# A change to a kernel

A Trainium2 kernel in raw Bass. Each change is traced through the code before it is run; then its result is given, and at the end why.

## The inputs

From the reference program:

~~~python
D_MODEL = 1024
BATCH = 1
SEQ = 128
DEPTH = 2
DEC_BATCH = 1
DEC_SEQ = 128
PAST_LEN = 128
F32 = jnp.float32
GRID_W = 64
HEAD_DIM = 64
HEADS_PER_GROUP = D_MODEL // (4 * HEAD_DIM)
MIX_WIDTH = 4 * HEADS_PER_GROUP * HEAD_DIM
WIN_HEADS = HEADS_PER_GROUP
WIN_KV_HEADS = WIN_HEADS // 2
WINDOW = 128
BLOCK = 128
DIFF_HEADS = HEADS_PER_GROUP
DIFF_HALF = HEAD_DIM // 2
MLA_HEADS = HEADS_PER_GROUP
MLA_Q_RANK = 3 * D_MODEL // 16
MLA_KV_RANK = D_MODEL // 8
MLA_NOPE = HEAD_DIM
MLA_ROPE = HEAD_DIM // 2
MLA_VDIM = HEAD_DIM
NA_HEADS = HEADS_PER_GROUP
NA_ROWS = 8
NA_COLS = 16
D_FF = ((8 * D_MODEL // 3 + 127) // 128) * 128
N_EXPERTS = 8
TOP_K = 2
D_FF_EXPERT = 7 * D_MODEL // 2
ROPE_THETA = 10000.0
EPS = 1e-6
NEG_INF = -1e30
DENSE_KEY_LIMIT = 2048
Q_BLOCK = 128
IN_WIDTH = sum(IN_SIZES)
kernel_name = 'hybrid_diffusion_parallel_heads_step'
~~~

The reference program's inputs, by name, type and shape:

~~~text
x_prompt: float32 [1, 128, 1024]
x_sample: float32 [1, 128, 1024]
cache_win_k: float32 [1, 2, 2, 128, 64]
cache_win_v: float32 [1, 2, 2, 128, 64]
cache_diff_k: float32 [1, 2, 4, 128, 64]
cache_diff_v: float32 [1, 2, 4, 128, 64]
cache_mla_ckv: float32 [1, 2, 128, 128]
cache_mla_kpe: float32 [1, 2, 128, 32]
cache_na_k: float32 [1, 2, 4, 128, 64]
cache_na_v: float32 [1, 2, 4, 128, 64]
c: float32 [1, 1024]
c_ctx: float32 [1024]
w_ada: float32 [2, 1024, 6144]
b_ada: float32 [2, 6144]
norm_mix_pre: float32 [2, 1024]
norm_mix_post: float32 [2, 1024]
norm_ffn_pre: float32 [2, 1024]
norm_ffn_post: float32 [2, 1024]
w_in: float32 [2, 1024, 2400]
w_o: float32 [2, 1024, 1024]
win_sink: float32 [2, 4]
diff_lq1: float32 [2, 32]
diff_lk1: float32 [2, 32]
diff_lq2: float32 [2, 32]
diff_lk2: float32 [2, 32]
diff_subln: float32 [2, 64]
mla_q_norm: float32 [2, 192]
mla_kv_norm: float32 [2, 128]
mla_wuq: float32 [2, 192, 384]
mla_wukv: float32 [2, 128, 512]
na_rpb: float32 [2, 4, 15, 31]
ffn_w_gate: float32 [1, 1024, 2816]
ffn_w_up: float32 [1, 1024, 2816]
ffn_w_down: float32 [1, 2816, 1024]
moe_router: float32 [1, 1024, 8]
moe_w_gate: float32 [1, 8, 1024, 3584]
moe_w_up: float32 [1, 8, 1024, 3584]
moe_w_down: float32 [1, 8, 3584, 1024]
~~~

## The kernel

This version passes the check below. Parts that the changes do not touch are left out, as marked.

~~~python
import math
from contextlib import ExitStack
import numpy as np
import concourse.bass as bass
from concourse import mybir
F32 = mybir.dt.float32
F32R = mybir.dt.float32r
I32 = mybir.dt.int32
ALU = mybir.AluOpType
ACT = mybir.ActivationFunctionType
AX = mybir.AxisListType.X
P = 128
D = 1024
KT = D // P
# ... lines 15 to 19 left out
RPB_R, RPB_C = 15, 31
IN_W = 2400
FF = 2816
NE = 8
FE = 3584
QR = 192
UNIT = 2048
NRAW = 6
NSPL = 3
WIN_N = 480
NWIN = IN_W // WIN_N
NFF = FF // 256
NJ = FE // 512
CAP = P
QA, KA, VA, QB, KB, VB, CQ, CKV, KPE, QD, KD, VD = 0, 256, 384, 512, 768, 1024, 1280, 1472, 1600, 1632, 1888, 2144
C_ID, C_UP, C_ONE, C_IOTA, C_ANTI, C_MASK = 0, 128, 256, 384, 512, 640
C_COS64, C_SIN64, C_COS32, C_SIN32, C_REV8, C_NEGH, C_SEL = 768, 832, 896, 928, 960, 968, 970
# ... lines 37 to 41 left out
K_WK, K_DK, K_NK, K_CKV, K_KPE, K_N = 0, 128, 384, 640, 768, 800
V_W, V_D, V_N, V_ALL = 0, 128, 384, 640
R_SINK, R_LAM, R_SUB, R_QN, R_KVN, R_N = 0, 4, 132, 196, 388, 516
# ... lines 45 to 50 left out
SCALE = {"A": HD ** -0.5, "B0": 32 ** -0.5, "B1": 32 ** -0.5, "D": HD ** -0.5, "C": 96 ** -0.5}
# ... lines 52 to 78 left out
    ffn = [("ffn", 0, n) for n in range(3 * NFF)]
    def ada(l, *ns):
        return [("ada", l, n) for n in ns]
# ... lines 82 to 96 left out
ADA = [u for u in STREAM if u[0] == "ada"]
SPLIT = [u for u in STREAM if u[0] != "ada"]
# ... lines 99 to 117 stand in the diff
            return p
# ... lines 119 to 123 left out
def win_u(l, j):
    return SPLIT.index(("win", l, 0)) + 2 * j
def wo_u(l, j):
    return SPLIT.index(("wo", l, 0)) + 2 * j
def y0_count(l, which, j=0):
    return 3 if which else 3 * l + j + 1
def y1_end(l, which, j=0):
    return FFN_U + 3 * NFF if which else wo_u(l, j) + 2
def sq_count(l, which, s, j=0):
    return 6 * l + 4 * which + (s if which else 2 * j + s) + 1
def bcast_row(src, l, n, parts=P):
    return bass.AP(tensor=src.tensor, offset=l * n, ap=[[0, parts], [1, n]])
def program(nc, ins, outs):
    (x_prompt, x_sample, cwk, cwv, cdk, cdv, cckv, ckpe, cnk, cnv, c_lat, c_ctx, w_ada, b_ada,
     n_mix_pre, n_mix_post, n_ffn_pre, n_ffn_post, w_in, w_o, win_sink, lq1, lk1, lq2, lk2, subln,
     q_norm, kv_norm, wuq_d, wukv_d, rpb, fwg, fwu, fwd, router, mwg, mwu, mwd, consts) = ins
    (y_prompt, y_sample, nwk, nwv, ndk, ndv, nckv, nkpe, nnk, nnv) = outs
    with ExitStack() as ctx:
        def sb(name, shape, dt=F32):
            return ctx.enter_context(nc.sbuf_tensor(name, shape, dt))
        def sem(name):
            return ctx.enter_context(nc.semaphore(name))
# ... lines 146 to 150 left out
        region = sb("region", [P, REGION])
        def region_r(name, o, shape):
# ... lines 153 to 158 stand in the diff
        x_hi_at = nc.sbuf_base
# ... lines 160 to 163 left out
        mrow = sb("mrow", [P, 2, 512])
        mod = sb("mod", [P, DEPTH, 6, KT, 2])
        mtmp = sb("mtmp", [P, KT, 2])
        bcol = sb("bcol", [P, DEPTH, 6, KT])
        gcol = sb("gcol", [P, 4, DEPTH, KT])
        stat = sb("stat", [P, 144])
        par = sb("par", [P, R_N])
        small = sb("small", [P, 256])
        otmp = sb("otmp", [P, 256])
# ... lines 173 to 183 left out
        proj = [region[:, s * IN_W:(s + 1) * IN_W] for s in range(2)]
# ... lines 185 to 191 left out
        kcache = region[:, o3:o3 + K_N]
# ... lines 193 to 197 left out
        hT = [region[:, D * s:D * (s + 1)] for s in range(2)]
        hrow = [region[:, 2048 + D * s:2048 + D * (s + 1)] for s in range(2)]
        sil = region[:, 4096:4608]
        hid = region[:, 4608:5120]
        acc = [region[:, 6144 + D * s:6144 + D * (s + 1)] for s in range(2)]
# ... lines 203 to 207 left out
        rtr = region[:, 9152:9216].rearrange("p (k e) -> p k e", k=KT)
        kp4 = [xn[:, 0, 384:512], xn[:, 1, 0:128], xn[:, 1, 128:256]]
# ... lines 210 to 214 left out
        ps = ctx.enter_context(nc.psum_tensor("ps", [P, 8, 512], F32))
        def ident(n=P):
            return cst[0:n, C_ID:C_ID + n]
        def h_of(l, which):
            return hT if which else hTn
        raw_in = [sem(f"raw_in{i}") for i in range(NRAW)]
        hi_done, lo_done, hi_used, used = sem("hi_done"), sem("lo_done"), sem("unit_hi_used"), sem("unit_used")
        in_cst, in_c, in_g = sem("in_cst"), sem("in_c"), sem("in_g")
        in_x = [sem("in_x0"), sem("in_x1")]
        in_rtr = sem("in_rtr")
        in_layer = [sem("in_layer0"), sem("in_layer1")]
        cond_T, cond_ready = sem("cond_T"), sem("cond_ready")
        col_T = sem("col_T")
# ... lines 228 to 234 stand in the diff
        cnorm = sem("c_norm")
        m_done = sem("moe_done")
        qr_ready = sem("qr_ready")
        prep_mm = [sem("prep_mm0"), sem("prep_mm1")]
# ... lines 239 to 243 left out
        psq, prs, gb, gbs, x_upd = (sem(n) for n in ("post_sq", "post_rstd", "gate_bcast", "gate_bcast_sbuf", "x_updated"))
        f_sil, f_h, f_T, f_hi, f_lo = (sem(n) for n in ("ffn_silu", "ffn_h", "ffn_hT", "ffn_h_hi", "ffn_h_lo"))
        r_mm, r_rowT, r_row, r_diff, r_exp, r_pos, r_ready = (sem(n) for n in ("rt_logits", "rt_rows", "rt_rows_evac", "rt_diff", "rt_exp", "rt_pos", "rt_ready"))
        m_pick, m_gath, m_xhi, m_xlo, m_pw, m_bT, m_back = (sem(n) for n in ("moe_pick", "moe_gather", "moe_x_hi", "moe_x_lo", "moe_pick_w", "moe_back_T", "moe_back"))
        m_sil, m_h, m_T, m_hi, m_lo = (sem(n) for n in ("moe_silu", "moe_h", "moe_hT", "moe_h_hi", "moe_h_lo"))
        m_y0, m_y1, m_c, m_acc = (sem(n) for n in ("moe_y_half0", "moe_y_half1", "moe_comb", "moe_acc"))
        out_ctx = [sem("out_ctx0"), sem("out_ctx1")]
        out_x = sem("out_x")
        pool_step, act_step, dve_step = sem("pool_step"), sem("act_step"), sem("dve_step")
        NOUT = 8 * 16
        N_LAYER = (6 + 2 + 6 + 8 + 4) * 16
        def row_ps(m):
            return ps[:, row_bank(m), :]
        def col_ps(l, k):
            return ps[:, COL_BANK.get((l, k), 1), 0:16]
# ... lines 259 to 296 left out
        def T_bank(l, which, s):
            return 4 * s if l or which else 2 * s
# ... lines 299 to 311 left out
            return ps[:, 4:6, :].rearrange("p a (b k) -> p (a b) k", b=2)
# ... lines 313 to 320 stand in the diff
        def _(sp):
# ... lines 322 to 337 left out
            def ffn_gu(slot, w, f):
                fetch(slot, raw[:, slot, :].rearrange("p (k n) -> p k n", k=KT),
                      w[0, :, bass.ds(256 * f, 256)].rearrange("(k p) n -> p k n", p=P))
            def ffn_d(slot, f):
                fetch(slot, raw[:, slot, :].rearrange("p (t n) -> p t n", t=2),
                      fwd[0, bass.ds(256 * f, 256), :].rearrange("(t p) n -> p t n", p=P))
            def load(r):
                what, l, n = STREAM[r]
                if what == "ada":
                    rows4(r, w_ada[l], 512 * (n % 2), 512, 512 * (n // 2))
                elif what == "win":
                    rows4(r, w_in[l], 512 * (n % 2), WIN_N, WIN_N * (n // 2))
                elif what == "wo":
                    rows4(r, w_o[l], 512 * (n % 2), 512, 512 * (n // 2))
                else:
                    slot_free(r)
                    f, k = (n + 1) // 3, (n + 1) % 3
                    if n < 2:
                        ffn_gu(r % NRAW, (fwg, fwu)[n], 0)
                    elif n == 3 * NFF - 1:
                        ffn_d(r % NRAW, NFF - 1)
                    elif k < 2:
# ... lines 360 to 378 stand in the diff
                      w[0, bass.ds(e, 1), 512 * h:512 * h + 512, bass.ds(512 * j, 512)]
# ... lines 380 to 434 left out
        def _(pool):
            steps = [0]
            def link(i):
                steps[0] += 1
                i.then_inc(pool_step, 1)
                pool.wait_ge(pool_step, steps[0])
# ... lines 441 to 498 left out
            def context_outputs(l):
# ... lines 500 to 505 left out
                pool.dma_start(nckv[0, l], proj[0][:, CKV:CKV + P]).then_inc(out_ctx[l], 16)
            for l in range(DEPTH):
                if l == 0:
                    pool.memset(qz[:, 4:6, :, :, :], 0.0)
# ... lines 510 to 516 stand in the diff
                    pool.wait_ge(csq, n + 1)
# ... lines 518 to 544 left out
        def _(act):
# ... lines 546 to 553 left out
            def split_to(end):
                for u in range(split[0], end):
                    hi(0, u)
                split[0] = max(split[0], end)
            steps = [0]
            def link(i):
                steps[0] += 1
                i.then_inc(act_step, 1)
                act.wait_ge(act_step, steps[0])
            act.wait_ge(in_c, 32)
            act.activation(rows_s, rows_c, ACT.Silu).then_inc(cond_silu, 1)
            def rows(l, k):
                m = SECTIONS.index((l, k))
                if m >= 2:
                    act.wait_ge(col_T, m - 1)
                act.wait_ge(ada_used, ada_end(l, 4 * k + 3))
                act.activation(mrow[:, m % 2, :], row_ps(m), ACT.Copy).then_inc(row_evac, 1)
# ... lines 571 to 577 left out
            def norm_scale(l, which, s):
                q = 4 * l + 2 * which + s
                act.wait_ge(nrs, q + 1)
# ... lines 581 to 590 stand in the diff
# ... lines 591 to 622 left out
            def post_sq(l, which, s):
                q = 4 * l + 2 * which + s
                act.wait_ge(psq, sq_count(l, 1, s) - 1)
                if q < 6:
                    y_done(l, 1, s)
                    src, dst = ps[:, 2 + 2 * s:4 + 2 * s, :], junk.rearrange("p (a b) -> p a b", a=2)
# ... lines 629 to 638 stand in the diff
                    act.activation(sil.rearrange("p (s n) -> p s n", s=2), ps[:, 6:8, 0:256], ACT.Silu).then_inc(f_sil, 1)
                def h_round(f):
                    act.wait_ge(f_T, f + 1)
                    act.activation(h_hi[:, :], ps[:, 0, :], ACT.Copy).then_inc(f_hi, 1)
                def block(t, c, f, begun=False):
                    if not begun:
# ... lines 645 to 662 stand in the diff
                split_to(FFN_U + 3 * NFF)
                split_to(win_u(1, 0) + 1)
                rows(1, 0)
# ... lines 666 to 675 stand in the diff
            def gathered_hi(n):
                act.wait_ge(m_gath, n + 1)
                act.activation(x_hi[:, 0, :].rearrange("p (a b) -> p a b", a=2), ps[:, 4:6, :], ACT.Copy).then_inc(m_xhi, 1)
# ... lines 679 to 730 left out
            for l in range(DEPTH):
                if l == 0:
                    for s in range(2):
                        norm_sq(0, 0, s)
                    for s in range(2):
# ... lines 736 to 775 stand in the diff
# ... lines 776 to 785 left out
                for s in range(2):
                    act.wait_ge(oT, 2 * l + s + 1)
# ... lines 788 to 814 stand in the diff
# ... lines 815 to 821 left out
        def _(dve):
            steps, split = [0], [0]
            def link(i):
                steps[0] += 1
                i.then_inc(dve_step, 1)
                dve.wait_ge(dve_step, steps[0])
# ... lines 828 to 833 left out
            def split_to(end):
                for u in range(split[0], end):
                    lo(0, u)
                split[0] = max(split[0], end)
            def b2(v, n):
                return v.unsqueeze(2).to_broadcast([P, v.shape[1], n])
# ... lines 840 to 850 left out
            def section(l, k):
# ... lines 852 to 862 stand in the diff
                dve.wait_ge(mod_ready, sections[0])
# ... lines 864 to 877 stand in the diff
                    n = slice(512 * h, 512 * h + 512)
                    dve.wait_ge(nhi, 2 * q + h + 1)
                    dve.tensor_sub(x_lo[:, s, n], h_of(l, which)[s][:, n], x_hi[:, s, n]).then_inc(nlo, 1)
# ... lines 881 to 954 left out
            def soft_out(l, i):
# ... lines 956 to 970 left out
                if it == "B1":
# ... lines 972 to 974 left out
                    dve.tensor_reduce(stat[:, st:st + 4], otmp[:, :].rearrange("p (h d) -> p h d", h=4), AX,
                                      ALU.add).then_inc(dsq, 1)
# ... lines 977 to 983 stand in the diff
# ... lines 984 to 991 left out
            def ffn():
# ... lines 993 to 999 left out
                def block(t, c, f, begun=False, middle=None):
                    if not begun:
                        lo(t, c)
                    lo(t, c + 1)
                    h_rest(f)
                    if middle is not None:
# ... lines 1006 to 1020 stand in the diff
                h_rest(NFF - 1)
                section(1, 0)
                split_to(win_u(1, 0) + 2)
            def route():
                R = [rt[:, i, :].rearrange("p (s e) -> p s e", s=2) for i in range(8)]
# ... lines 1026 to 1029 left out
                def first_max(sel, v, m):
                    link(dve.tensor_reduce(m, v, AX, ALU.max))
                    link(dve.tensor_tensor(eq, v, b2(m, NE), ALU.is_equal))
# ... lines 1033 to 1048 stand in the diff
                link(dve.tensor_mul(g2, ex, g1))
# ... lines 1050 to 1052 left out
                link(dve.memset(pos[:, :, :, :], -1.0 - 2 * P))
# ... lines 1054 to 1068 stand in the diff
                    dve.tensor_scalar(pick[:, s, :], iota, pos[:, p, s, bass.ds(e, 1)], None, ALU.is_equal)
# ... lines 1070 to 1133 left out
            for l in range(DEPTH):
                lam_init = 0.8 - 0.6 * math.exp(-0.3 * l)
                if l == 0:
# ... lines 1137 to 1139 left out
                    for s in range(2):
                        dve.wait_ge(nT, 2 * s + 2)
                        last = dve.tensor_tensor(h[s], ps[:, 2 * s:2 * s + 2, :].rearrange("p a (b t) -> p (a b) t", t=P),
                                                 b2(mod[:, 0, 1, :, s], P), ALU.mult)
# ... lines 1144 to 1152 stand in the diff
                    split_to(2)
                else:
# ... lines 1155 to 1160 stand in the diff
                        norm_lo(1, 0, s)
                for j in range(NWIN):
                    split_to(min(win_u(l, j) + 4, win_u(l, NWIN)))
                    dve.wait_ge(used, win_u(l, j) + 2)
# ... lines 1165 to 1190 stand in the diff
                                                    scale=1.0, scalar=0.0, op0=ALU.mult, op1=ALU.add, accum_out=lam[:, i:i + 1])
# ... lines 1192 to 1219 left out
                for s in range(2):
# ... lines 1221 to 1223 left out
                    if s == 0:
                        split_to(wo_u(l, 0) + 3)
# ... lines 1226 to 1232 stand in the diff
                dve.wait_ge(out_ctx[l], NOUT)
# ... lines 1234 to 1239 left out
                if l == 0:
                    norm_lo(l, 1, 1)
# ... lines 1242 to 1247 stand in the diff
            n = dve.value_load(flag[0:1, 0:1], min_val=0, max_val=2 * P)
# ... lines 1249 to 1256 left out
        def _(pe):
# ... lines 1258 to 1302 left out
            def columns(l, k):
                m = SECTIONS.index((l, k))
# ... lines 1305 to 1321 stand in the diff
                    last = pe.transpose(ps[:, T_bank(l, which, s) + k // 4, cols(k % 4, P)], xn[:, s, cols(k, P)], ident())
                    if k % 4 == 3:
                        last.then_inc(nT, 1)
            def norm_ready(l, which, s, h):
# ... lines 1326 to 1339 stand in the diff
            def prep(l, s, k):
# ... lines 1341 to 1493 left out
            def out_projection(l):
                out_T(l, 0)
                for j in range(2):
                    for s in range(2):
# ... lines 1498 to 1504 left out
                                out_T(l, 1)
# ... lines 1506 to 1512 stand in the diff
                    ada(l, n)
            def dense():
                def gate_up(t, c, up):
                    products(t, c, [(ps[:, 6 + s, 256 * up:256 * up + 256], *xcols(s, k), cols(k, 256), k == 0, k == KT - 1)
                                    for s in range(2) for k in range(KT)])
                def hidden_T(f):
                    pe.wait_ge(f_h, f + 1)
                    for s in range(2):
                        for r in range(2):
                            last = pe.transpose(ps[:, 0, cols(2 * s + r, P)], hid[:, 256 * s + P * r:256 * s + P * r + P], ident())
                    last.then_inc(f_T, 1)
                def down(t, c, f, first=False, final=False):
                    pe.wait_ge(f_hi, f + 1)
                    pe.wait_ge(f_lo, f + 1)
                    products(t, c, [(ps[:, 2 + 2 * s + n, :], h_hi[:, 256 * s + P * r:256 * s + P * r + P],
# ... lines 1528 to 1541 stand in the diff
                    for up in range(2):
                        products_of(s, FFN_U + up,
                                    [(ps[:, 6 + s, 256 * up:256 * up + 256], *xcols(s, k), cols(k, 256), k == 0, k == KT - 1)
# ... lines 1545 to 1572 stand in the diff
                pe.wait_ge(f_lo, f + 1)
                for s in range(2):
# ... lines 1575 to 1578 left out
                    if s == 0:
# ... lines 1580 to 1604 stand in the diff
# ... lines 1605 to 1611 left out
                def gate_up(t, c, up):
                    for h in range(2):
                        products(t, c + h, [(ps[:, 6 + up, :], *xcols(0, 4 * h + k), cols(k, 512), h == 0 and k == 0, h == 1 and k == 3)
                                            for k in range(4)])
                def hidden_T(n):
                    pe.wait_ge(m_h, n + 2)
                    for r in range(4):
                        last = pe.transpose(ps[:, 0, cols(r, P)], hid[:, cols(r, P)], ident())
                    last.then_inc(m_T, 1)
                def down(t, c, n, first=False, final=False):
                    pe.wait_ge(m_hi, n + 1)
                    pe.wait_ge(m_lo, n + 1)
                    for h in range(2):
                        products(t, c + h, [(ps[:, 2 + q, :], h_hi[:, cols(2 * h + r, P)], h_lo[:, cols(2 * h + r, P)],
                                             slice(1024 * r + 512 * q, 1024 * r + 512 * q + 512),
                                             first and h == 0 and r == 0, final and h == 1 and r == 1)
                                            for r in range(2) for q in range(2)])
# ... lines 1629 to 1637 left out
                def expert(e, first):
# ... lines 1639 to 1668 left out
                    gather(e + 1)
# ... lines 1670 to 1675 stand in the diff
                expert(0, True)
# ... lines 1677 to 1679 left out
            for l in range(DEPTH):
# ... lines 1681 to 1715 left out
# ... lines 1716 to 1725 stand in the diff
# ... lines 1726 to 1749 left out
~~~

## The check

Each version is built for the chip and then run in the instruction-level simulator with its race detector on. The run must end, and the outputs must be finite and agree with the reference within bounds. A version can fail by a data race, a semaphore race, a deadlock, NaN or inf, wrong values, a read of memory that it has not written, or a refusal by the build. The simulator fills memory that was never written with NaN and refuses most reads of bytes that still belong to an earlier tile.

## Change 1, to the kernel above

~~~diff
--- before.py
+++ after.py
@@ -99,19 +99,21 @@
 AT = {u: r for r, u in enumerate(STREAM)}
 FFN_U = SPLIT.index(("ffn", 0, 0))
 MOE_R, MOE_U = len(STREAM), len(SPLIT)
-FLOOP = 3
-FTAIL = 8 + 6 * (FLOOP - 1)
 SECTIONS = [(l, k) for l in range(DEPTH) for k in (1, 0, 2, 3, 4, 5)]
 ROW_BANK = {(0, 1): 7, (0, 0): 6, (1, 1): 1, (1, 0): 1}
-COL_BANK = {(0, 1): 7, (0, 0): 6}
+COL_BANK = {(0, 1): 7, (0, 0): 6, (1, 5): 3}
 def row_bank(m):
     return ROW_BANK.get(SECTIONS[m], 7)
 def slot(c):
     if c < 9:
         return (c + 2) % 3
-    if c == 9 or c == win_u(1, NWIN) - 1:
+    if c == 9:
         return 0
-    return c % 3 if c < win_u(1, NWIN) else (c + 1) % 3
+    if c == FFN_U + 1:
+        return 3
+    if c <= FFN_U:
+        return c % 3
+    return (c + 2) % 3 if c < win_u(1, NWIN) else -c % 3
 def prev_in_slot(c):
     for p in range(c - 1, c - 7, -1):
         if p >= 0 and slot(p) == slot(c):
@@ -153,6 +155,7 @@
             return nc.alloc_sbuf_tensor_at(name, shape, F32R, offset=region_at + 4 * o)
         y_hi, y_lo = region_r("y_hi", 5120, [P, D]), region_r("y_lo", 9216, [P, D])
         back = region_r("back", 8704, [P, 2, P])
+        w_hi4, w_lo4 = region_r("w_hi4", 2048, [P, UNIT]), region_r("w_lo4", 5120, [P, UNIT])
         cst = sb("cst", [P, C_N])
         x = sb("x", [P, 2, D])
         xn = sb("xn", [P, 2, D])
@@ -228,7 +231,8 @@
         qz_zero, cond_silu, init_T, init_cols = sem("qz_zero"), sem("cond_silu"), sem("init_T"), sem("init_cols")
         ada_used, row_evac, mod_ready = sem("ada_unit_used"), sem("row_evac"), sem("mod_ready")
         win_mm0, y_mm0 = sem("win_s0_done"), sem("y_s0_done")
-        nsq, nrs, nxn, nT, nh, nhi, nlo = (sem(n) for n in ("norm_sq", "norm_rstd", "norm_rows", "norm_T", "norm_h", "norm_hi", "norm_lo"))
+        nsq, nrs, nxn, nT, nhi, nlo = (sem(n) for n in ("norm_sq", "norm_rstd", "norm_rows", "norm_T", "norm_hi", "norm_lo"))
+        nh = [sem("norm_h_half0"), sem("norm_h_half1")]
         win_evac = [sem("win_evac0"), sem("win_evac1")]
         roped, kp4_ready = sem("roped"), [sem("kp4_ready0"), sem("kp4_ready1")]
         csq, crs = sem("c_sq"), sem("c_rstd")
@@ -313,8 +317,12 @@
         def width(u):
             return 4 * WIN_N if u < MOE_U and SPLIT[u][0] == "win" else UNIT
         def split_hi(c, n):
+            if slot(c) == 3:
+                return w_hi4[:, n]
             return w_hi[:, slot(c), n] if slot(c) < 2 else w_hi3[:, n]
         def split_lo(c, n):
+            if slot(c) == 3:
+                return w_lo4[:, n]
             return w_lo[:, slot(c), n] if slot(c) < 2 else w_lo3[:, n]
         block = ctx.enter_context(nc.Block())
         @block.sync
@@ -360,19 +368,7 @@
                         ffn_gu(r % NRAW, (fwg, fwu)[k], f)
                     else:
                         ffn_d(r % NRAW, f - 1)
-            for r in range(AT["ffn", 0, 8]):
-                load(r)
-            with sp.Fori(1, FLOOP) as i:
-                for k in range(2):
-                    for q in range(3):
-                        n = 2 + 3 * k + q
-                        sp.wait_ge(lo_done, 6 * i + (FFN_U + n - NRAW + 1))
-                        slot = AT["ffn", 0, n] % NRAW
-                        if q < 2:
-                            ffn_gu(slot, (fwg, fwu)[q], 2 * i + (k + 1))
-                        else:
-                            ffn_d(slot, 2 * i + k)
-            for r in range(AT["ffn", 0, FTAIL], MOE_R):
+            for r in range(MOE_R):
                 load(r)
             def moe_gu(slot, w, e, j, h):
                 fetch(slot, raw[:, slot, :].rearrange("p (k n) -> p k n", k=4),
@@ -510,7 +506,7 @@
                     for s in range(2):
                         norm_rstd(0, 0, s)
                     layer_loads(0)
-                pool.wait_ge(used, win_u(l, 3) + 1)
+                pool.wait_ge(used, max(c for c in range(win_u(l, 0), win_u(l, NWIN)) if slot(c) == 2) + 1)
                 pool.memset(qz[:, 0:4, :, :, :], 0.0).then_inc(qz_zero, 1)
                 for s in range(2):
                     n = 2 * l + s
@@ -581,10 +577,21 @@
                 for h in range(2):
                     act.activation(xn[:, s, 512 * h:512 * h + 512], x[:, s, 512 * h:512 * h + 512], ACT.Copy,
                                    scale=stat[:, 3 * q + 2:3 * q + 3]).then_inc(nxn, 1)
+            def norm_h(l, which, s):
+                q = 4 * l + 2 * which + s
+                h = h_of(l, which)[s]
+                act.wait_ge(nT, 2 * q + 2)
+                act.wait_ge(mod_ready, SECTIONS.index((l, 3 * which + (0 if which == 0 else 1))) + 1)
+                for k in range(4, KT):
+                    src, scale = ps[:, T_bank(l, which, s) + 1, P * (k - 4):P * (k - 4) + P], mod[:, l, 3 * which + 1, k, s:s + 1]
+                    if q < 2:
+                        src, scale = h[:, P * k:P * k + P], 1.0
+                    last = act.activation(h[:, P * k:P * k + P], src, ACT.Identity, bias=mod[:, l, 3 * which, k, s:s + 1], scale=scale)
+                last.then_inc(nh[1], 1)
             def norm_hi(l, which, s):
                 q = 4 * l + 2 * which + s
                 for h in range(2):
-                    act.wait_ge(nh, 2 * q + h + 1)
+                    act.wait_ge(nh[h], q + 1)
                     act.activation(x_hi[:, s, 512 * h:512 * h + 512], h_of(l, which)[s][:, 512 * h:512 * h + 512],
                                    ACT.Copy).then_inc(nhi, 1)
             def prep(l, k):
@@ -629,10 +636,9 @@
                 else:
                     src, dst = acc[s], junk
                 act.activation(dst, src, ACT.Square, accum_out=stat[:, 24 + 3 * q:25 + 3 * q]).then_inc(psq, 1)
-            def gate_rows(l, which, s, b):
-                q = 4 * l + 2 * which + s
-                act.wait_ge(gb, q + 1)
-                act.activation(xn[:, s, :].rearrange("p (a b) -> p a b", a=2), ps[:, b:b + 2, :], ACT.Copy).then_inc(gbs, 1)
+            def gate_rows(l, which, s, n, b):
+                act.wait_ge(gb, 2 * (4 * l + 2 * which + s) + n + 1)
+                act.activation(xn[:, s, 512 * n:512 * n + 512], ps[:, b, :], ACT.Copy).then_inc(gbs, 1)
             def ffn():
                 def silu(gu_end):
                     act.wait_ge(used, gu_end)
@@ -645,18 +651,13 @@
                         hi(t, c)
                     hi(t, c + 1)
                     h_round(f)
+                    if 1 <= f <= 4:
+                        gate_rows(0, 1, (f - 1) // 2, (f - 1) % 2, 1)
                     hi(t, c + 2)
                     silu(6 * t + c + 2)
-                for s in range(2):
-                    gate_rows(0, 1, s, 2 + 2 * s)
                 silu(FFN_U + 2)
-                for k in range(2):
-                    block(0, FFN_U + 2 + 3 * k, k, begun=k == 0)
-                with act.Fori(1, FLOOP) as i:
-                    for k in range(2):
-                        block(i, FFN_U + 2 + 3 * k, 2 * i + k)
-                for f in range(2 * FLOOP, NFF - 1):
-                    block(0, FFN_U + 2 + 3 * f, f)
+                for f in range(NFF - 1):
+                    block(0, FFN_U + 2 + 3 * f, f, begun=f == 0)
                     if f == 7:
                         rows(1, 1)
                 split[0] = FFN_U + 2 + 3 * (NFF - 1)
@@ -666,10 +667,13 @@
                 h_round(NFF - 1)
                 split_to(win_u(1, 0) + 2)
             def route():
-                act.wait_ge(r_rowT, 1)
-                act.activation(hrow[0].rearrange("p (a b) -> p a b", a=2), ps[:, 0:2, :], ACT.Copy).then_inc(r_row, 1)
                 for s in range(2):
-                    gate_rows(1, 1, s, 2 * s)
+                    act.wait_ge(r_rowT, s + 1)
+                    act.activation(hrow[s].rearrange("p (a b) -> p a b", a=2), ps[:, 4 * s:4 * s + 2, :], ACT.Copy).then_inc(r_row, 1)
+                    if s == 0:
+                        split_to(MOE_U + 3)
+                    for n in range(2):
+                        gate_rows(1, 1, s, n, 6 + n)
                 act.wait_ge(r_diff, 1)
                 act.activation(rt[:, 11, 8:10], rt[:, 11, 6:8], ACT.Exp).then_inc(r_exp, 1)
                 act.activation(rt[:, 9, 0:1], rt[:, 11, 6:7], ACT.Copy).then_inc(m_sil, 1)
@@ -736,40 +740,43 @@
                         norm_scale(0, 0, s)
                     rows(0, 1)
                     rows(0, 0)
-                    norm_hi(0, 0, 0)
-                    split_to(1)
-                    norm_hi(0, 0, 1)
-                    split_to(2)
+                    for s in range(2):
+                        norm_h(0, 0, s)
+                        norm_hi(0, 0, s)
+                        split_to(s + 1)
                 else:
                     for s in range(2):
                         post_sq(0, 1, s)
                     norm_sq(1, 0, 0)
                     norm_scale(1, 0, 0)
                     norm_sq(1, 0, 1)
+                    norm_h(1, 0, 0)
                     norm_hi(1, 0, 0)
                     norm_scale(1, 0, 1)
+                    norm_h(1, 0, 1)
                     norm_hi(1, 0, 1)
                     rows(1, 2)
                     act.wait_ge(out_ctx[0], NOUT)
+                def c_sq(s):
+                    act.wait_ge(win_evac[s], NWIN * l + NWIN - 1)
+                    o, r = 192 * s, 48 + 6 * (2 * l + s)
+                    act.activation(xn[:, 0, o:o + QR], proj[s][:, CQ:CQ + QR], ACT.Square, accum_out=stat[:, r:r + 1])
+                    act.activation(otmp[:, 128 * s:128 * s + P], proj[s][:, CKV:CKV + P], ACT.Square,
+                                   accum_out=stat[:, r + 1:r + 2]).then_inc(csq, 1)
                 for j in range(NWIN):
                     split_to(min(win_u(l, j) + 3, win_u(l, NWIN)))
+                    if j == NWIN - 1:
+                        c_sq(1)
                     act.wait_ge(win_mm0, NWIN * l + j + 1)
                     for dst, src in proj_copies(0, j):
                         last = act.activation(dst, src, ACT.Copy)
                     last.then_inc(win_evac[0], 1)
+                    if j == NWIN - 2:
+                        c_sq(0)
+                        act.activation(kp4[0].rearrange("p (h d) -> p h d", h=4),
+                                       proj[0][:, KPE:KPE + 32].unsqueeze(1).to_broadcast([P, 4, 32]), ACT.Copy).then_inc(kp4_ready[0], 1)
                     split_to(min(win_u(l, j) + 4, win_u(l, NWIN)))
-                def c_sq(s):
-                    act.wait_ge(win_evac[s], NWIN * (l + 1))
-                    o, r = 192 * s, 48 + 6 * (2 * l + s)
-                    act.activation(xn[:, 0, o:o + QR], proj[s][:, CQ:CQ + QR], ACT.Square, accum_out=stat[:, r:r + 1])
-                    act.activation(otmp[:, 128 * s:128 * s + P], proj[s][:, CKV:CKV + P], ACT.Square,
-                                   accum_out=stat[:, r + 1:r + 2]).then_inc(csq, 1)
-                c_sq(0)
-                act.activation(kp4[0].rearrange("p (h d) -> p h d", h=4),
-                               proj[0][:, KPE:KPE + 32].unsqueeze(1).to_broadcast([P, 4, 32]), ACT.Copy).then_inc(kp4_ready[0], 1)
                 for k in range(len(FIRST[0])):
-                    if k == 1:
-                        c_sq(1)
                     prep(l, k)
                 act.wait_ge(lam_s, l + 1)
                 act.activation(lam[:, 2:4], lam[:, 0:2], ACT.Exp).then_inc(lam_e, 1)
@@ -788,27 +795,33 @@
                     act.activation(x_hi[:, s, :].rearrange("p (a b) -> p a b", a=2), o_T(s), ACT.Copy).then_inc(o_hi, 1)
                     if s == 0:
                         split_to(wo_u(l, 0) + 3)
-                gate_rows(l, 0, 0, 0)
+                for n in range(2):
+                    gate_rows(l, 0, 0, n, n)
                 post_half(l, 0, 0)
                 split_to(wo_u(l, 0) + 4)
-                gate_rows(l, 0, 1, 0)
+                for n in range(2):
+                    gate_rows(l, 0, 1, n, n)
                 post_half(l, 1, 0)
-                split_to(wo_u(l, 2) + 1)
+                split_to(wo_u(l, 2) + 2 - l)
                 post_half(l, 0, 1)
                 norm_sq(l, 1, 0)
                 norm_scale(l, 1, 0)
                 post_half(l, 1, 1)
+                norm_h(l, 1, 0)
                 if l == 0:
                     norm_hi(l, 1, 0)
-                split_to(wo_u(l, 2) + 2)
                 norm_sq(l, 1, 1)
+                if l:
+                    rows(l, 5)
                 norm_scale(l, 1, 1)
-                rows(l, 5)
+                if l == 0:
+                    rows(l, 5)
+                norm_h(l, 1, 1)
                 if l == 0:
                     norm_hi(l, 1, 1)
                     split_to(FFN_U + 3)
                     ffn()
-            split_to(MOE_U + 3)
+            split_to(MOE_U + 2)
             route()
             moe(0)
             act.wait_ge(r_ready, 1)
@@ -852,11 +865,15 @@
                 sections[0] += 1
                 assert SECTIONS[sections[0] - 1] == (l, k)
                 dve.wait_ge(col_T, sections[0])
-                src = col_ps(l, k).rearrange("p (k s) -> p k s", s=2)
+                src = col_ps(l, k).rearrange("p (t i s) -> p i t s", i=2, s=2)
+                def col(v):
+                    return v.rearrange("p (i t) -> p i t", i=2).unsqueeze(3).to_broadcast([P, 2, 4, 2])
+                def two(v):
+                    return v.rearrange("p (i t) s -> p i t s", i=2)
                 if k % 3 == 0:
-                    dve.tensor_tensor(mod[:, l, k, :, :], src, b2(bcol[:, l, k, :], 2), ALU.add).then_inc(mod_ready, 1)
+                    dve.tensor_tensor(two(mod[:, l, k, :, :]), src, col(bcol[:, l, k, :]), ALU.add).then_inc(mod_ready, 1)
                 else:
-                    link(dve.tensor_tensor(mtmp[:, :, :], src, b2(bcol[:, l, k, :], 2), ALU.add))
+                    link(dve.tensor_tensor(two(mtmp[:, :, :]), src, col(bcol[:, l, k, :]), ALU.add))
                     g = gcol[:, {1: 0, 2: 1, 4: 2, 5: 3}[k], l, :]
                     dve.scalar_tensor_tensor(out=mod[:, l, k, :, :], in0=mtmp[:, :, :], scalar=1.0 if k % 3 == 1 else 0.0,
                                              in1=b2(g, 2), op0=ALU.add, op1=ALU.mult).then_inc(mod_ready, 1)
@@ -864,14 +881,12 @@
             def norm_h(l, which, s):
                 q = 4 * l + 2 * which + s
                 h = h_of(l, which)[s]
-                for k in range(KT):
-                    if k % 4 == 0:
-                        dve.wait_ge(nT, 2 * q + k // 4 + 1)
-                    last = dve.tensor_scalar(h[:, P * k:P * k + P], ps[:, T_bank(l, which, s) + k // 4, P * (k % 4):P * (k % 4) + P],
+                dve.wait_ge(nT, 2 * q + 1)
+                for k in range(4):
+                    last = dve.tensor_scalar(h[:, P * k:P * k + P], ps[:, T_bank(l, which, s), P * k:P * k + P],
                                              mod[:, l, 3 * which + 1, k, s:s + 1], mod[:, l, 3 * which, k, s:s + 1],
                                              ALU.mult, ALU.add)
-                    if k % 4 == 3:
-                        last.then_inc(nh, 1)
+                last.then_inc(nh[0], 1)
             def norm_lo(l, which, s):
                 q = 4 * l + 2 * which + s
                 for h in range(2):
@@ -977,7 +992,7 @@
             def gated(l, which, s, j=None):
                 q = 4 * l + 2 * which + s
                 dve.wait_ge(psq, sq_count(l, which, s, j))
-                dve.wait_ge(gbs, q + 1)
+                dve.wait_ge(gbs, 2 * q + 2)
                 g = xn[:, s, :].rearrange("p (a b) -> p a b", a=2)
                 y = ps[:, 2 + 2 * s:4 + 2 * s, :] if q < 6 else acc[s].rearrange("p (a b) -> p a b", a=2)
                 if j is None:
@@ -1006,15 +1021,9 @@
                         section(*middle)
                     lo(t, c + 2)
                     hidden(f + 1)
-                section(0, 5)
                 hidden(0)
-                for k in range(2):
-                    block(0, FFN_U + 2 + 3 * k, k, begun=k == 0)
-                with dve.Fori(1, FLOOP) as i:
-                    for k in range(2):
-                        block(i, FFN_U + 2 + 3 * k, 2 * i + k)
-                for f in range(2 * FLOOP, NFF - 1):
-                    block(0, FFN_U + 2 + 3 * f, f, middle=(1, 1) if f == 8 else None)
+                for f in range(NFF - 1):
+                    block(0, FFN_U + 2 + 3 * f, f, begun=f == 0, middle={0: (0, 5), 8: (1, 1)}.get(f))
                 split[0] = FFN_U + 2 + 3 * (NFF - 1)
                 split_to(FFN_U + 3 * NFF)
                 split_to(win_u(1, 0) + 1)
@@ -1033,16 +1042,16 @@
                     link(dve.tensor_tensor(eq, eq, rev, ALU.mult))
                     link(dve.tensor_reduce(t, eq, AX, ALU.max))
                     link(dve.tensor_tensor(sel, eq, b2(t, NE), ALU.is_equal))
-                dve.wait_ge(r_rowT, 2)
-                dve.tensor_copy(hrow[1].rearrange("p (a b) -> p a b", a=2), ps[:, 2:4, :]).then_inc(r_row, 1)
                 dve.wait_ge(r_mm, 1)
-                link(dve.tensor_copy(logit, ps[:, 4, 0:16].rearrange("p (s e) -> p s e", s=2)))
+                link(dve.tensor_copy(logit, ps[:, 2, 0:16].rearrange("p (s e) -> p s e", s=2)))
                 first_max(sel1, logit, m1)
                 link(dve.scalar_tensor_tensor(out=rest, in0=sel1, scalar=-3.0e38, in1=logit, op0=ALU.mult, op1=ALU.add))
                 first_max(sel2, rest, m2)
                 link(dve.tensor_add(mask, sel1, sel2))
                 dve.tensor_sub(dm, m2, m1).then_inc(r_diff, 1)
-                split_to(MOE_U + 3)
+                for s in range(2):
+                    last = dve.memset(acc[s], 0.0)
+                last.then_inc(m_h, 1)
                 dve.wait_ge(r_exp, 1)
                 link(dve.tensor_scalar(tmp[:, 0, 0:2], ex, 1.0, None, ALU.add))
                 link(dve.reciprocal(g1, tmp[:, 0, 0:2]))
@@ -1054,15 +1063,12 @@
                 link(dve.tensor_add(comb[:, :, 0:NE], wt, tmp))
                 dve.wait_ge(r_pos, 1)
                 for s in range(2):
-                    link(dve.scalar_tensor_tensor(out=tmp[:, s, :], in0=ps[:, 6, 8 * s:8 * s + 8], scalar=1.0,
+                    link(dve.scalar_tensor_tensor(out=tmp[:, s, :], in0=ps[:, 3, 8 * s:8 * s + 8], scalar=1.0,
                                                   in1=mask[:, s, :], op0=ALU.add, op1=ALU.mult))
                 for p in range(2):
                     link(dve.tensor_scalar(pos[:, p, :, 0:NE], tmp, 1.0 + CAP * p, None, ALU.subtract))
-                link(dve.tensor_reduce(mx[:, 0:1], ps[:, 6, 16:24], AX, ALU.max))
+                link(dve.tensor_reduce(mx[:, 0:1], ps[:, 3, 16:24], AX, ALU.max))
                 dve.tensor_copy(flag[:, :], mx[:, 0:1]).then_inc(r_ready, 1)
-                for s in range(2):
-                    last = dve.memset(acc[s], 0.0)
-                last.then_inc(m_h, 1)
             def picks(p, e):
                 iota = cst[:, C_IOTA:C_IOTA + P]
                 for s in range(2):
@@ -1144,9 +1150,7 @@
                     link(last)
                     section(0, 0)
                     for s in range(2):
-                        for n in range(2):
-                            dve.tensor_tensor(h[s][:, 4 * n:4 * n + 4, :], h[s][:, 4 * n:4 * n + 4, :],
-                                              b2(mod[:, 0, 0, 4 * n:4 * n + 4, s], P), ALU.add).then_inc(nh, 1)
+                        dve.tensor_tensor(h[s][:, 0:4, :], h[s][:, 0:4, :], b2(mod[:, 0, 0, 0:4, s], P), ALU.add).then_inc(nh[0], 1)
                     norm_lo(0, 0, 0)
                     split_to(1)
                     norm_lo(0, 0, 1)
@@ -1155,6 +1159,7 @@
                     gated(0, 1, 0)
                     residual(0, 1, 0)
                     gated(0, 1, 1)
+                    dve.wait_ge(nrs, 5)
                     residual(0, 1, 1)
                     for s in range(2):
                         norm_h(1, 0, s)
@@ -1165,26 +1170,29 @@
                     for dst, src in proj_copies(1, j):
                         last = dve.tensor_copy(dst, src)
                     last.then_inc(win_evac[1], 1)
-                dve.wait_ge(win_evac[1], NWIN * (l + 1))
-                dve.wait_ge(in_layer[l], N_LAYER)
-                if l == 0:
-                    dve.wait_ge(in_cst, 16)
-                link(rope(proj[1][:, QA:QA + 384], 6, 64))
-                link(rope(proj[1][:, QB:QB + 512], 16, 32))
-                link(rope(proj[1][:, KPE:KPE + 32], 1, 32))
-                dve.tensor_copy(kp4[1].rearrange("p (h d) -> p h d", h=4),
-                                proj[1][:, KPE:KPE + 32].unsqueeze(1).to_broadcast([P, 4, 32])).then_inc(roped, 1)
-                dve.tensor_copy(kp4[2].rearrange("p (h d) -> p h d", h=4),
-                                kcache[:, K_KPE:K_KPE + 32].unsqueeze(1).to_broadcast([P, 4, 32])).then_inc(kp4_ready[1], 1)
-                for s in range(2):
-                    dve.wait_ge(crs, 2 * l + s + 1)
-                    r = 48 + 6 * (2 * l + s)
-                    for o, n, g, c in ((CQ, QR, R_QN, 4), (CKV, P, R_KVN, 5)):
-                        v = proj[s][:, o:o + n]
-                        last = dve.scalar_tensor_tensor(out=v, in0=v, scalar=stat[:, r + c:r + c + 1], in1=par[:, g:g + n],
-                                                        op0=ALU.mult, op1=ALU.mult)
-                    last.then_inc(cnorm, 1)
-                dve.wait_ge(cnorm, 2 * l + 2)
+                    if j == 1:
+                        dve.wait_ge(win_evac[1], NWIN * l + 2)
+                        link(rope(proj[1][:, QA:QA + 384], 6, 64))
+                    if j == 2:
+                        dve.wait_ge(win_evac[1], NWIN * l + 3)
+                        link(rope(proj[1][:, QB:QB + 512], 16, 32))
+                        dve.wait_ge(in_layer[l], N_LAYER)
+                        dve.tensor_copy(kp4[2].rearrange("p (h d) -> p h d", h=4),
+                                        kcache[:, K_KPE:K_KPE + 32].unsqueeze(1).to_broadcast([P, 4, 32])).then_inc(kp4_ready[1], 1)
+                    if j == 3:
+                        dve.wait_ge(win_evac[1], NWIN * l + 4)
+                        link(rope(proj[1][:, KPE:KPE + 32], 1, 32))
+                        dve.tensor_copy(kp4[1].rearrange("p (h d) -> p h d", h=4),
+                                        proj[1][:, KPE:KPE + 32].unsqueeze(1).to_broadcast([P, 4, 32])).then_inc(roped, 1)
+                        for s in range(2):
+                            dve.wait_ge(crs, 2 * l + s + 1)
+                            r = 48 + 6 * (2 * l + s)
+                            for o, n, g, c in ((CQ, QR, R_QN, 4), (CKV, P, R_KVN, 5)):
+                                v = proj[s][:, o:o + n]
+                                last = dve.scalar_tensor_tensor(out=v, in0=v, scalar=stat[:, r + c:r + c + 1], in1=par[:, g:g + n],
+                                                                op0=ALU.mult, op1=ALU.mult)
+                            last.then_inc(cnorm, 1)
+                        dve.wait_ge(cnorm, 2 * l + 2)
                 for i in range(2):
                     o = R_LAM + 64 * i
                     last = dve.tensor_tensor_reduce(out=xn[:, 1, 512 + 32 * i:544 + 32 * i], in0=par[:, o:o + 32], in1=par[:, o + 32:o + 64],
@@ -1226,7 +1234,7 @@
                 gated(l, 0, 0, 0)
                 split_to(wo_u(l, 0) + 4)
                 gated(l, 0, 1, 0)
-                split_to(wo_u(l, 2) + 1)
+                split_to(wo_u(l, 2) + 2 - l)
                 gated(l, 0, 0, 1)
                 residual(l, 0, 0)
                 gated(l, 0, 1, 1)
@@ -1242,6 +1250,7 @@
                     split_to(FFN_U + 3)
                     ffn()
             section(1, 5)
+            split_to(MOE_U + 3)
             route()
             moe(0)
             dve.wait_ge(r_ready, 1)
@@ -1305,17 +1314,16 @@
                 pe.wait_ge(row_evac, m + 1)
                 if m:
                     pe.wait_ge(mod_ready, m)
-                for kt in range(KT):
-                    sel = C_SEL + 2 * (kt // 4)
-                    last = pe.matmul(col_ps(l, k)[:, 2 * kt:2 * kt + 2], mrow[:, m % 2, P * (kt % 4):P * (kt % 4) + P],
-                                     cst[:, sel:sel + 2], start=True, stop=True)
+                for kt in range(4):
+                    last = pe.matmul(col_ps(l, k)[:, 4 * kt:4 * kt + 4], mrow[:, m % 2, P * kt:P * kt + P],
+                                     cst[:, C_SEL:C_SEL + 4], start=True, stop=True)
                 last.then_inc(col_T, 1)
             def cols(k, n):
                 return slice(n * k, n * k + n)
             def norm_T(l, which, s):
                 q = 4 * l + 2 * which + s
                 if q >= 2:
-                    pe.wait_ge(gbs, q - q % 2)
+                    pe.wait_ge(gbs, 2 * (q - q % 2))
                 for k in range(KT):
                     if k % 4 == 0:
                         pe.wait_ge(nxn, 2 * q + k // 4 + 1)
@@ -1326,14 +1334,11 @@
                 q = 4 * l + 2 * which + s
                 pe.wait_ge(nhi, 2 * q + h + 1)
                 pe.wait_ge(nlo, 2 * q + h + 1)
-            def gates(l, which, s, b):
-                q = 4 * l + 2 * which + s
+            def gates(l, which, s, n, b):
                 k = 3 * which + 2
                 pe.wait_ge(mod_ready, SECTIONS.index((l, k)) + 1)
-                if s:
-                    pe.wait_ge(gbs, q)
-                for i in range(KT):
-                    last = pe.matmul(ps[:, b + i // 4, cols(i % 4, P)], mod[:, l, k, i, s:s + 1].to_broadcast([P, P]), ident(),
+                for i in range(4):
+                    last = pe.matmul(ps[:, b, cols(i, P)], mod[:, l, k, 4 * n + i, s:s + 1].to_broadcast([P, P]), ident(),
                                      start=True, stop=True)
                 last.then_inc(gb, 1)
             prep_last = {}
@@ -1506,7 +1511,10 @@
                         if s == 0:
                             last.then_inc(y_mm0, 1)
                         if j == 0:
-                            gates(l, 0, s, 0)
+                            if s:
+                                pe.wait_ge(gbs, 2 * (4 * l + 1))
+                            for n in range(2):
+                                gates(l, 0, s, n, n)
                 ada(l, 20)
                 norm_T(l, 1, 0)
                 for n in (21, 22, 23):
@@ -1528,14 +1536,24 @@
                                      h_lo[:, 256 * s + P * r:256 * s + P * r + P], slice(1024 * r + 512 * n, 1024 * r + 512 * n + 512),
                                      first and r == 0, final and r == 1)
                                     for s in range(2) for r in range(2) for n in range(2)])
-                def block(t, c, f, first=False, middle=None):
+                def block(c, f):
                     pe.wait_ge(f_h, f + 1)
-                    gate_up(t, c, 0)
+                    gate_up(0, c, 0)
                     hidden_T(f)
-                    if middle is not None:
-                        columns(*middle)
-                    gate_up(t, c + 1, 1)
-                    down(t, c + 2, f, first=first)
+                    if f == 0:
+                        columns(0, 5)
+                    if 1 <= f <= 4:
+                        pe.wait_ge(gbs, f + 3)
+                        gates(0, 1, (f - 1) // 2, (f - 1) % 2, 1)
+                    if f == 8:
+                        columns(1, 1)
+                    gate_up(0, c + 1, 1)
+                    if f == 9:
+                        ada(1, 2)
+                        ada(1, 3)
+                    down(0, c + 2, f, first=f == 0)
+                    for n in {6: (4, 5), 7: (6, 7), 8: (0, 1)}.get(f, ()):
+                        ada(1, n)
                 for s in range(2):
                     if s:
                         pe.wait_ge(row_evac, SECTIONS.index((0, 5)) + 1)
@@ -1545,28 +1563,9 @@
                                      for k in range(KT)], None if up else lambda h: norm_ready(0, 1, s, h))
                         if s == up == 0:
                             norm_T(0, 1, 1)
-                columns(0, 5)
-                for s in range(2):
-                    gates(0, 1, s, 2 + 2 * s)
-                pe.wait_ge(gbs, 4)
-                for k in range(2):
-                    block(0, FFN_U + 2 + 3 * k, k, first=k == 0)
-                with pe.Fori(1, FLOOP) as i:
-                    for k in range(2):
-                        block(i, FFN_U + 2 + 3 * k, 2 * i + k)
-                for f in range(2 * FLOOP, NFF - 2):
-                    block(0, FFN_U + 2 + 3 * f, f, middle=(1, 1) if f == 8 else None)
-                    for n in {6: (4, 5), 7: (6, 7), 8: (0, 1)}[f]:
-                        ada(1, n)
-                f, c = NFF - 2, FFN_U + 2 + 3 * (NFF - 2)
-                pe.wait_ge(f_h, f + 1)
-                gate_up(0, c, 0)
-                hidden_T(f)
-                gate_up(0, c + 1, 1)
-                for n in (2, 3):
-                    ada(1, n)
-                down(0, c + 2, f)
-                f, c = NFF - 1, c + 3
+                for f in range(NFF - 1):
+                    block(FFN_U + 2 + 3 * f, f)
+                f, c = NFF - 1, FFN_U + 3 * NFF - 1
                 hidden_T(f)
                 columns(1, 0)
                 pe.wait_ge(f_hi, f + 1)
@@ -1580,25 +1579,31 @@
                         last.then_inc(y_mm0, 1)
             def route():
                 pe.wait_ge(in_rtr, 16)
-                pe.wait_ge(nh, 16)
                 for s in range(2):
+                    if s:
+                        columns(1, 5)
+                        norm_T(1, 1, 1)
+                        for n in range(2):
+                            gates(1, 1, 0, n, 6 + n)
+                    for h in range(2):
+                        pe.wait_ge(nh[h], 6 + s + 1)
                     for k in range(KT):
-                        last = pe.matmul(ps[:, 4, cols(s, NE)], hT[s][:, cols(k, P)], rtr[:, k, :], start=k == 0, stop=k == KT - 1)
-                last.then_inc(r_mm, 1)
-                for s in range(2):
+                        last = pe.matmul(ps[:, 2, cols(s, NE)], hT[s][:, cols(k, P)], rtr[:, k, :], start=k == 0, stop=k == KT - 1)
+                    if s:
+                        last.then_inc(r_mm, 1)
                     for k in range(KT):
-                        last = pe.transpose(ps[:, 2 * s + k // 4, cols(k % 4, P)], hT[s][:, cols(k, P)], ident())
+                        last = pe.transpose(ps[:, 4 * s + k // 4, cols(k % 4, P)], hT[s][:, cols(k, P)], ident())
                     last.then_inc(r_rowT, 1)
-                pe.wait_ge(r_row, 2)
-                for s in range(2):
-                    gates(1, 1, s, 2 * s)
+                pe.wait_ge(gbs, 14)
+                for n in range(2):
+                    gates(1, 1, 1, n, 6 + n)
                 pe.wait_ge(r_diff, 1)
                 up, one = cst[:, C_UP:C_UP + P], cst[:, C_ONE:C_ONE + P]
                 mask = [rt[:, 5, cols(s, NE)] for s in range(2)]
                 for n, pair in enumerate(((up, None), (one, up), (one, one))):
                     for s, m in enumerate(pair):
                         if m is not None:
-                            last = pe.matmul(ps[:, 6, cols(n, NE)], m, mask[s], start=s == 0, stop=s == 1 or pair[1] is None)
+                            last = pe.matmul(ps[:, 3, cols(n, NE)], m, mask[s], start=s == 0, stop=s == 1 or pair[1] is None)
                 last.then_inc(r_pos, 1)
             def moe(p):
                 b = MOE_U + 42 * NE * p
@@ -1670,6 +1675,7 @@
                     down(7 * e, b + 40, n0 + (NJ - 1), final=True)
                 if p == 0:
                     pe.wait_ge(r_row, 2)
+                    pe.wait_ge(gbs, 16)
                 else:
                     pe.wait_ge(m_acc, 16)
                 gather(0)
@@ -1716,10 +1722,6 @@
                 if l == 0:
                     dense()
                     pe.wait_ge(f_h, NFF)
-            norm_T(1, 1, 1)
-            pe.wait_ge(nh, 14)
-            columns(1, 5)
-            pe.wait_ge(mod_ready, len(SECTIONS))
             route()
             moe(0)
             pe.wait_ge(r_ready, 1)
~~~

### Trace

1. Hunks in diff order.
   - Slots: `FLOOP` goes, `slot(c)` is new, slot 3 serves `c == FFN_U + 1`, and `COL_BANK` puts (1,5) in bank 3.
   - Region: `w_hi4` at words 2048..4095, `w_lo4` at 5120..7167.
   - Semaphores: `nh` becomes two.
   - SP, ACT, DVE, PE: FFN loops unrolled.
   - Pool: qz memset wait recomputed.
   - ACT: new `norm_h` for k 4..7, per-bank `gate_rows`, `c_sq` moved into the window loop, and `split_to(wo_u(l, 2) + 2 - l)` moved earlier.
   - DVE: `section` layout, halved `norm_h`, ropes moved into the window loop, acc memset earlier.
   - PE: four-column `columns`, per-bank `gates`, FFN gates in bank 1, `route` rearranged over banks 0 to 7.

2. Slots. The window has 10 units, `wo` 4, the FFN 33. The stream thus gives `FFN_U` = 14, `win_u(1,0)` = 47, `wo_u(1,0)` = 57, `MOE_U` = 61. Units 10..14 take slots 1,2,0,1,2; unit 15 takes 3; 16,17,18 take 0,1,2; 54,55,56 take 2,0,1; 57..63 take 0,2,1,0,2,1,0. Each repeated slot lies within the six-unit search. The Pool wait is 7 for layer 0 and 55 for layer 1, matching the last slot-2 units 6 and 54. This closes.

3. Column layout. `last = pe.matmul(col_ps(l, k)[:, 4 * kt:4 * kt + 4]` writes column 4t+2i+s. `"p (t i s) -> p i t s"` reads it as k = 4i+t, and `mod` and `bcol` use `(i t)`. For t=1, i=1, s=0 that is column 6 and k=5. Correct.

4. Gate counts. `gb` and `gbs` now rise by 2 per q. `norm_T` waits for 2(q − q%2): 4, 8, 12. In the FFN, `pe.wait_ge(gbs, f + 3)` is 4 at f=1 and 7 at f=4, each time the evacuation of the previous use of bank 1. `columns(0, 5)` in bank 1 is read by DVE before `mod_ready` 6, which `gates` awaits. `ada(1, 4)` into bank 1 at f=6 follows splits that ACT issues after `gate_rows` at f=4. Route waits for 14 before reusing banks 6,7 and `moe` waits for 16. This closes.

5. Window loop: can the early `c_sq` deadlock? At j=3 ACT evacuates, squares s=0, then splits unit 9 (slot 0, previous 7). DVE at j=3 needs hi of unit 9, then evacuates s=1, so `win_evac[1]` reaches 4. ACT at j=4 waits for exactly 4, then `csq` reaches 2 and Pool can raise `crs`. CQ, CKV and KPE end at 1632, under 4·480 = 1920. There is no cycle. QA plus KA ends at 384 (under 480), and QB plus KB at 1024 (under 1440).

6. The removed `dve.wait_ge(in_cst, 16)`: DVE has already waited for `nT`, and the transposes read `ident()` from cst on PE. The order comes through PE. `roped` now precedes DVE's last window copy into proj[1] columns 1920..2399. Whether PE waits for `win_evac[1]` there lies in left-out lines, so nothing is concluded.

7. ACT `norm_h`, first trip q=0: DVE's `link(last)` precedes `section(0, 0)`, and ACT waits for `mod_ready` 2, so the in-place bias add is ordered. For q ≥ 2 DVE reads the first T bank and ACT the second, so the banks differ. The reads of `mod` are covered, since (l,4) follows (l,3).

8. What protects the destination at which=1? `hT[0]` is region 0..1023, and ACT writes 512..1023. The same words are `proj[0]` 512..1023, holding KB from 768. `NOUT = 8 * 16` counts eight output DMAs. One is printed: `pool.dma_start(nckv[0, l], proj[0][:, CKV:CKV + P]).then_inc(out_ctx[l], 16)`. The others are in left-out lines, but the eight outputs `nwk`..`nnv` match the count. DVE guards its own hT writes by `dve.wait_ge(out_ctx[l], NOUT)`. Before the change, DVE alone wrote hT after that wait. ACT's new waits are `nT` and `mod_ready` for (l,4). `nT` depends on ACT's row scaling and PE, neither of which shows the DMA wait. The place of section (l,4) in DVE's order is left out.

9. The same question for `w_hi4`. In layer 0, `split_to(wo_u(l, 2) + 2 - l)` is `split_to(16)`, so it includes unit 15, slot 3. ACT runs it right after `post_half(l, 1, 0)`. Its hi write covers region 2048..4095, which is `proj[0]` 2048..2399, including VD from 2144, and part of `proj[1]`. The printed ACT lines between `oT` and this split hold waits for `gb` and the half-sum semaphores, but none for `out_ctx[0]`. ACT's only printed wait on it is at the start of layer 1. DVE's wait comes later, after `gated(l, 0, 1, 1)`, which itself needs ACT work issued after the split. So DVE's wait cannot order ACT's write of unit 15. The Trainium skill's DMA page makes only the full completion count proof that a DMA is done with its bytes; issue by Pool is no such proof.

10. Could another path cover step 9? PE reads of proj are finished, since `gate_rows` for s=1 follows `out_T(l, 1)` on PE. `w_lo4` at 5120..7167 lies outside proj and its attention readers are done too. The open reader is the output DMA of `proj[0]` columns 2144..2399. A covering wait would have to stand in left-out lines, and the printed ones give none. The old code put unit 15 in ordinary `w_hi`, so it needed no such wait there.

11. Route. Transposes for s=0 go to banks 0,1 after `nh[h]` ≥ 7, and for s=1 to banks 4,5 after ≥ 8. Logits in bank 2 and columns in bank 3 follow the last reads of y for s=0. The two logit groups are closed in turn, so a clear of bits does no harm, as the Trainium skill's PSUM page describes. ACT splits unit 63 after the first row copy, which does not depend on DVE's wait for it. No cycle.

12. Weighing: counts, banks and slots hold. Two new ACT writes reach `proj[0]` storage ahead of any printed order with the output DMAs: unit 15 into `w_hi4`, then the half of `hT`. The DMAs were issued much earlier and values would likely be right, so the race detector would be the first to object. The forecast is a data race, tempered by the left-out lines that could hold the missing order.

Verdict before the run: it fails with a data race (chance of passing: 42 in 100).

### Result

The version failed with a data race.

~~~text
RaceCondition: Single-core race (core 0)
WRITE(w_hi4_52) without proper synchronization with prior op READ(region) that updates out_ctx0 to 80, but this WRITE only waited on out_ctx0 >= 0. The prior op is SDMA packets on SWDGE queue 0 (qPoolDynamic) engines 0,1,2,3,4,5,6,7,8,9,10,11,12,13,14,15 (#40 on engine 0).
Prior Instruction I-746 :  PL DMACopy out=[dt.float32@out_8_set:[[64, 128], [8192, 4], [1, 64]]] in=[dt.float32@region_set+1888:[[11904, 128], [64, 4], [1, 64]]] queue=qPoolDynamic mode=Copy oob_is_err=True cce_op=AluOpType.bypass single_packet=False ant_dge_precooked=False  update:S[out_ctx0]+=16
Current Instruction I-1120 : ACT Activation wait:S[raw_in5]>=96 out=[dt.float32r@w_hi4_52_set:[[2048, 128], [1, 2048]]] in=[dt.float32@raw_set+10240:[[12288, 128], [1, 2048]], 0, 1, 0] func=ActivationFunctionType.Copy  update:S[hi_done]++1
~~~

## Trying a fix

Step 9 found this: `w_hi4_52` is unit 15's ACT write, and I-746 reads `region` 1888..2143, overlapping it at 2048..2143. ACT waited for 0 of `out_ctx0`. It needs `NOUT` before this split; one wait per layer there also covers step 8's `norm_h` writes.

~~~diff
--- before.py
+++ after.py
@@ -803,4 +803,5 @@
                     gate_rows(l, 0, 1, n, n)
                 post_half(l, 1, 0)
+                act.wait_ge(out_ctx[l], NOUT)
                 split_to(wo_u(l, 2) + 2 - l)
                 post_half(l, 0, 1)
~~~

At 128, `out_ctx[l]` proves all eight output DMAs complete before ACT writes `w_hi4` or either half of `hT`. The outputs come from `proj[0]`, so Pool likely issues them without needing later ACT work; a deadlock would need the opposite. The larger risk is a race hidden so far: `w_lo4` against left-out tiles, or `roped` preceding DVE's last window copy. The patch itself adds only a wait, so passing is more likely than not. Chance of passing: 70 in 100.

The patched version passed the check.

The pass confirms that the added wait orders ACT behind the output DMAs without a deadlock; the patched version was not run on a chip. It cures the fault. The wait also holds back ACT's split of unit 14, which goes to slot 2 and not to `w_hi4`, and ACT's later work. Layer 1's split does not use slot 3, so of the new ACT writes traced here only `norm_h` can need the wait there. The forecast's "either half of `hT`" is wrong: ACT writes 512..1023 of each `hT`. "The outputs come from `proj[0]`" guesses at left-out lines.

## Why change 1 failed

The Trainium skill's DMA page gives the rule: only the full completion count proves that a DMA has finished with its bytes. Before the change unit 15 had slot 15 % 3 = 0, in `w_hi`, likely outside `region`, and DVE alone wrote `hT`, behind its own wait. On a chip a late DMA could store weight words in the output; it is issued much earlier, so damage is possible rather than certain.

The trace in hindsight. The first forecast, a data race, was right, and step 9 decided it. Step 10 is false in "The open reader is the output DMA of `proj[0]` columns 2144..2399": the DMA that the message names reads columns 1888 to 2143, and the one for `VD` is likely a second reader. Step 4 is false in "each time the evacuation of the previous use of bank 1": at f=1 the count of 4 stands for the attention gates, and `columns(0, 5)` has used bank 1 since. The wait for `mod_ready` that the step names next orders that use, so its conclusion is not touched. Steps 9 and 10 left room for a covering wait in left-out lines; the message settles that none ordered this write. Step 8's doubt about `hT` stays unsettled for the failing version, since the place of section (l,4) is not printed; in the patched version the new wait precedes ACT's `norm_h(l, 1, 0)` in both layers.

To carry over. When a change gives a buffer an alias over storage that DMAs may still read, check that each engine that makes a new write there has itself waited, or is ordered behind a wait, for their full completion count, or is otherwise ordered behind their completion; a later wait on another engine does not help.
